# A change to a kernel

A Trainium2 kernel in Tile for eight cores. Each change is traced through the code before it is run; then its result is given, and at the end why.

## The inputs

From the reference program:

~~~python
D_MODEL = 1024
BATCH = 1
SEQ = 1024
DEPTH = 1
GRID_W = 64
CTX_LEN = 256
EPS = 1e-6
ROPE_THETA = 10000.0
Q_BLOCK = 128
BRANCH_WIDTH = D_MODEL // 2
N_BRANCH = 3
DA_HEADS = 4
DA_V_DIM = BRANCH_WIDTH // DA_HEADS
DA_QK_DIM = DA_V_DIM // 2
POOL_WINDOWS = (2, 4, 8, 16)
POOL_GROUPS = 4
POOL_GROUP = BRANCH_WIDTH // POOL_GROUPS
WA_HEAD_DIM = 64
WA_HEADS = BRANCH_WIDTH // WA_HEAD_DIM
WA_KV_HEADS = 2
WA_GROUP = WA_HEADS // WA_KV_HEADS
WA_WINDOW = 128
WA_BLOCK = 128
D_FF = ((8 * D_MODEL + 3 * 256 - 1) // (3 * 256)) * 256
IN_SPLITS = (
    DA_HEADS * 2 * DA_QK_DIM,
    DA_HEADS * 2 * DA_QK_DIM,
    DA_HEADS * DA_V_DIM,
    BRANCH_WIDTH,
    WA_HEADS * WA_HEAD_DIM,
    WA_KV_HEADS * WA_HEAD_DIM,
    WA_KV_HEADS * WA_HEAD_DIM,
    N_BRANCH * D_MODEL,
)
kernel_name = 'hybrid_diffattn_pool_swa_adaln_block'
_drawn_inputs = setup_float32
def setup_float32(seed: int = 0) -> dict:
    key = jax.random.key(0)
    ks = jax.random.split(key, 17)
    def nrm(k, shape, s):
        return jax.random.normal(k, shape, jnp.float32) * s
    return {
        'x': nrm(ks[0], (BATCH, SEQ, D_MODEL), 1.0),
        'c': nrm(ks[1], (BATCH, D_MODEL), 1.0),
        'ctx': nrm(ks[2], (BATCH, CTX_LEN, D_MODEL), 1.0),
        'c_ctx': nrm(ks[3], (D_MODEL,), 1.0),
        'w_ada': nrm(ks[4], (DEPTH, D_MODEL, 6 * D_MODEL), 0.5 * D_MODEL ** -0.5),
        'b_ada': nrm(ks[5], (DEPTH, 6 * D_MODEL), 0.02),
        'norm_g': 1.0 + nrm(ks[6], (DEPTH, 4, D_MODEL), 0.02),
        'w_in': nrm(ks[7], (DEPTH, D_MODEL, IN_WIDTH), D_MODEL ** -0.5),
        'da_lambda': nrm(ks[8], (DEPTH, 4, DA_QK_DIM), 0.1),
        'da_subln_g': 1.0 + nrm(ks[9], (DEPTH, DA_V_DIM), 0.02),
        'pool_w': nrm(ks[10], (DEPTH, POOL_GROUPS, POOL_GROUP, POOL_GROUP), POOL_GROUP ** -0.5),
        'pool_scale': 1.0 + nrm(ks[11], (DEPTH, BRANCH_WIDTH), 0.02),
        'wa_sink': nrm(ks[12], (DEPTH, WA_HEADS), 0.5),
        'w_branch': nrm(ks[13], (DEPTH, N_BRANCH, BRANCH_WIDTH, D_MODEL), BRANCH_WIDTH ** -0.5),
        'w_out': nrm(ks[14], (DEPTH, D_MODEL, D_MODEL), D_MODEL ** -0.5),
        'w_ffn_in': nrm(ks[15], (DEPTH, D_MODEL, 2 * D_FF), D_MODEL ** -0.5),
        'w_ffn_out': nrm(ks[16], (DEPTH, D_FF, D_MODEL), D_FF ** -0.5),
    }
def setup_float32(seed=0):
    import zlib
    import numpy as np
    out = dict(_drawn_inputs(seed))
    spreads = {}
    factors = {'norm_g': 4.145, 'da_lambda': 5.024, 'da_subln_g': 8.0, 'pool_scale': 8.0, 'wa_sink': 8.0}
    for name, (base, spread) in spreads.items():
        noise = np.random.default_rng([zlib.crc32(name.encode()), seed]).standard_normal(out[name].shape)
        drawn = base * np.exp(spread * noise) if base else spread * noise
        out[name] = jnp.asarray(drawn.astype(out[name].dtype))
    for name, factor in factors.items():
        out[name] = (out[name] * factor).astype(out[name].dtype)
    return out
def setup_inputs():
    return {k: jnp.asarray(v).astype(jnp.bfloat16) for k, v in setup_float32(0).items()}
~~~

## The kernel

This version passes the check below. Parts that the changes do not touch are left out, as marked.

~~~python
import math
import numpy as np
import concourse.bass as bass
from concourse import mybir
from concourse.libnrt import (
    PhysicalAddress,
    get_dma_mask_from_physical,
    logical_to_physical_core_id,
)
BF = mybir.dt.bfloat16
F32 = mybir.dt.float32
AL = mybir.AluOpType
AF = mybir.ActivationFunctionType
AX = mybir.AxisListType
POOL = mybir.EngineType.Pool
PE = mybir.EngineType.PE
SP = mybir.EngineType.SP
GROUPS = [list(range(8))]
NEG = -1.0e30
EPS = 1e-6
def input_shard_spec():
    return {
        "w_branch": (None, None, None, "hbm"),
        "w_out": (None, "hbm", None),
        "w_ffn_out": (None, "hbm", None),
        "pool_w": (None, "hbm", None, None),
        "pool_scale": (None, "hbm"),
        "wa_sink": (None, "hbm"),
    }
def _bf16(a):
    import ml_dtypes
    return np.ascontiguousarray(a).astype(ml_dtypes.bfloat16)
def _tables():
    ident = np.eye(128, dtype=np.float32)
    perm = np.zeros((128, 128), np.float32)
# ... lines 36 to 43 left out
    sn = np.sin(ang)[:, p].T.reshape(128, 8, 128)
    rope = np.zeros((8, 128, 2, 2, 128), np.float32)
    q = np.arange(128)[:, None]
    j = np.arange(128)[None, :]
    before = np.where(j >= q, 0.0, NEG)
    after = np.where(j <= q, 0.0, NEG)
    full = np.full((128, 128), NEG)
    mask = np.zeros((8, 128, 2, 2, 128), np.float32)
    pm = np.zeros((8, 128, 2, 2, 256), np.float32)
    ph = np.zeros((8, 16, 2, 256), np.float32)
    for r in range(8):
        pr, s = r // 2, r % 2
        for i, t in enumerate((r, r ^ 1)):
            rope[r, :, 0, i] = cs[:, t]
            rope[r, :, 1, i] = sn[:, t]
            if t % 2 == 0:
                mask[r, :, i, 0] = after
                mask[r, :, i, 1] = full if pr == 0 else before
            else:
                mask[r, :, i, 0] = before
                mask[r, :, i, 1] = full if pr == 3 else after
        for gi in range(2):
            w = (2, 4, 8, 16)[2 * s + gi]
            for o in range(256):
                rel = o ^ (128 * s)
                t = pr * 256 + o
                lo, hi = max(t - w // 2, 0), min(t + w - w // 2, 1024)
                for src in range(lo, hi):
                    k = src - pr * 256
                    v = 1.0 / (hi - lo)
                    if 0 <= k < 256:
                        pm[r, k % 128, (k // 128) ^ s, gi, rel] += v
                    elif k < 0:
                        ph[r, k + 8, gi, rel] += v
                    else:
                        ph[r, 8 + k - 256, gi, rel] += v
                pm[r, o % 128, (o // 128) ^ s, gi, rel] -= 1.0
    return ident, perm, rope.reshape(8, 128, 2, 256), mask.reshape(8, 128, 2, 256), pm, ph
def kernel(tc, ins, outs):
    nc = tc.nc
    with (
        tc.sbuf_pool(name="big", bufs=1) as sb,
        tc.sbuf_pool(name="wk", bufs=2) as wk,
        tc.psum_pool(name="ps", bufs=2) as ps,
        tc.manual_schedule(),
    ):
        _body(tc, nc, ins, outs, sb, wk, ps)
def _peer(arm, rank):
    phys = logical_to_physical_core_id(arm.logical - arm.logical % 8 + rank)
    pa = PhysicalAddress.from_phys(phys)
    mask = get_dma_mask_from_physical(arm.pa.phys, pa.phys)
    return pa, mask
def _body(tc, nc, ins, outs, sb, wk, ps):
    ident_np, perm_np, rope_np, mask_np, pm_np, ph_np = _tables()
    d_ident = nc.inline_tensor(_bf16(ident_np), name="c_ident")
    d_perm = nc.inline_tensor(_bf16(perm_np), name="c_perm")
    d_rope = nc.inline_tensor(_bf16(rope_np), name="c_rope")
    d_mask = nc.inline_tensor(_bf16(mask_np), name="c_mask")
    d_pm = nc.inline_tensor(_bf16(pm_np), name="c_pm")
    d_ph = nc.inline_tensor(_bf16(ph_np), name="c_ph")
    scr = nc.dram_tensor("scr", [16, 128], BF)
    def T(shape, dt, name, pool=sb, **kw):
        return pool.tile(shape, dt, name=name, **kw)
    def pS(name):
        return ps.tile([128, 1024], F32, name=name, tag="S")
    def pW(name, dt=F32):
        return ps.tile([128, 512 if dt == F32 else 1024], dt, name=name, tag="w", bufs=4)
    mod1 = T([128, 8, 2, 2], F32, "mod1")
    mod2 = T([128, 8, 4], F32, "mod2")
    kk = T([128, 4, 3, 320], BF, "kk")
    vv = T([128, 4, 2, 320], BF, "vv")
    vc = T([128, 2, 320], BF, "vc")
    yT = T([128, 2, 2, 6, 128], BF, "yT")
    mixr = T([128, 1024], BF, "mixr")
    h2T = T([128, 2, 8, 128], BF, "h2T")
    ffr = T([128, 1024], BF, "ffr")
    fin = T([128, 1024], BF, "fin")
    gat = nc.dram_tensor("gat", [2, 8, 128, 512], BF)
    ident = T([128, 128], BF, "ident")
    perm = T([128, 128], BF, "perm")
    crow = T([16, 128], BF, "crow")
    rows = T([68, 128], BF, "rows")
# ... lines 126 to 129 left out
    W1 = sb.tile([128, 8, 1408], BF, name="W1", tag="W1")
# ... lines 131 to 133 left out
    Wo = Wbo[:, 6144:10240].rearrange("p (k f) -> p k f", k=4)
    rope = T([128, 2, 256], BF, "rope")
    mask = T([128, 2, 256], BF, "mask")
    pm = T([128, 2, 2, 256], BF, "pm")
    ph = T([16, 2, 256], BF, "ph")
    poolw = T([128, 2, 128], BF, "poolw")
    g13 = T([128, 2, 1024], BF, "g13")
    gsub = T([128, 128], BF, "gsub")
    lamv = T([128, 4, 64], BF, "lamv")
    sink = T([128, 4], BF, "sink")
    CK, CV, CVW, CKW, CU, CQ, CQW = 0, 256, 512, 576, 640, 896, 1152
    w_in = ins["w_in"][0].rearrange("(k p) f -> p k f", p=128)
    w_ada = ins["w_ada"][0].rearrange("(k p) f -> p k f", p=128)
    w_fi = ins["w_ffn_in"][0].rearrange("(k p) f -> p k f", p=128)
    ld = nc.sync.dma_start
    nc.scalar.dma_start(out=crow[0:8, :], in_=ins["c"][0].rearrange("(k p) -> k p", p=128))
    nc.scalar.dma_start(out=crow[8:16, :], in_=ins["c_ctx"].rearrange("(k p) -> k p", p=128))
    pid = nc.sync.partition_id()
    par = pid % 2
    pair = pid // 2
    def load_cols(dst_off, n, base, step):
        ld(out=W1[:, :, dst_off : dst_off + n], in_=w_in[:, :, bass.ds(par * step + base, n)])
    n_after = [0]
    def after(src):
        i = n_after[0]
        n_after[0] += 1
        ld(out=scr[i : i + 1, 0:1], in_=src)
    ld(out=wa1[:], in_=w_ada[:, :, bass.ds(pid * 256, 256)])
    ld(out=ident[:], in_=d_ident[:, :])
    ld(out=xC[0:64, :], in_=ins["ctx"][0, bass.ds(pair * 64, 64), :])
    ld(out=xC[64:72, :], in_=ins["x"][0, bass.ds((pair * 256 + 1016) % 1024, 8), :])
    ld(out=xC[72:80, :], in_=ins["x"][0, bass.ds((pair * 256 + 256) % 1024, 8), :])
    ld(out=xA[:, 0, :], in_=ins["x"][0, bass.ds(pid * 128, 128), :])
    ld(out=xA[:, 1, :], in_=ins["x"][0, bass.ds(pair * 256 + (128 - par * 128), 128), :])
    load_cols(CK, 256, 512, 256)
    ld(out=rows[0:48, :], in_=ins["b_ada"][0].rearrange("(k p) -> k p", p=128))
    ld(out=rows[48:56, :], in_=ins["norm_g"][0, 0].rearrange("(k p) -> k p", p=128))
    ld(out=rows[56:64, :], in_=ins["norm_g"][0, 2].rearrange("(k p) -> k p", p=128))
    ld(out=rows[64:66, :], in_=ins["pool_scale"][0].rearrange("(k p) -> k p", p=128))
    ld(out=rows[66:68, :], in_=ins["pool_scale"][0].rearrange("(k p) -> k p", p=128))
    load_cols(CKW, 64, 2560, 64)
    ld(out=perm[:], in_=d_perm[:, :])
    ld(out=rope[:], in_=d_rope[bass.ds(pid, 1)].rearrange("a p b c -> (a p) b c"))
    load_cols(CV, 256, 1024, 256)
    load_cols(CVW, 64, 2688, 64)
    load_cols(CQ, 256, 0, 256)
    load_cols(CQW, 256, 2048, 256)
    load_cols(CU, 256, 1536, 256)
    ld(out=pm[:], in_=d_pm[bass.ds(pid, 1)].rearrange("a p b c d -> (a p) b c d"))
    ld(out=ph[:], in_=d_ph[bass.ds(pid, 1)].rearrange("a p b c -> (a p) b c"))
    ld(out=poolw[:], in_=ins["pool_w"][0].rearrange("g c d -> c g d"))
    ld(out=lamv[:], in_=ins["da_lambda"].broadcast_to([128, 4, 64]))
    ld(out=sink[:], in_=ins["wa_sink"].broadcast_to([128, 4]))
    ld(out=gsub[:], in_=ins["da_subln_g"].broadcast_to([128, 128]))
    ld(out=mask[:], in_=d_mask[bass.ds(pid, 1)].rearrange("a p b c -> (a p) b c"))
    nhalf = T([128, 1], F32, "nhalf")
    nc.vector.memset(nhalf[:], -0.5)
    zero = T([128, 512], BF, "zero")
    nc.vector.memset(zero[:], 0.0)
    def warm(n):
        pz = pW("pz")
        for _ in range(n):
            nc.tensor.matmul(pz[:], zero[:, 0:128], zero[:], start=True, stop=True)
    def rsqrt(out, ss, scale, eps, rowsq=None, n=128):
        t = T([128, 1], F32, "rs_t", wk, bufs=4)
        if rowsq is None:
            nc.vector.tensor_scalar(out=t[0:n], in0=ss, scalar1=scale, scalar2=eps, op0=AL.mult, op1=AL.add)
        else:
            nc.vector.scalar_tensor_tensor(out=t[0:n], in0=ss, scalar=scale, in1=rowsq, op0=AL.mult, op1=AL.add)
        nc.gpsimd.tensor_tensor(out=out, in0=t[0:n], in1=nhalf[0:n], op=AL.pow)
    with tc.collective(
        replica_groups=GROUPS,
        shared_outs=[mod1[:], mod2[:], kk[:], vv[:], vc[:], yT[:], mixr[:], h2T[:], ffr[:], gat[:, :, :, :]],
        sems=14,
    ) as cc:
        (s_a1, s_a2, s_k, s_v, s_y1, s_yO, s_yP, s_m, s_h, s_f0, s_f1, s_o0, s_o1, _) = cc.sems
        def send_partner(pairs, sem, acq):
            for arm in tc.SwitchCoreId([POOL], n=128):
                pa, m = _peer(arm, (arm.logical % 8) ^ 1)
                for dst, src in pairs:
                    cc.remote_dma(dst, src, remote_sem=sem, pid=pa.pnc, routing_id=pa.rid, dma_engine_mask=m)
            cc.wait_inc(sem, 16 * len(pairs), acquire=acq, expected_ns=1800)
        ct = T([16, 128], F32, "ct")
        nc.scalar.activation(out=ct[:], in_=crow[:], func=AF.Tanh, scale=0.5)
        cs_ = T([16, 128], BF, "cs_")
        nc.vector.scalar_tensor_tensor(out=ct[:], in0=ct[:], scalar=1.0, in1=crow[:], op0=AL.add, op1=AL.mult)
        nc.vector.tensor_scalar_mul(out=cs_[:], in0=ct[:], scalar1=0.5)
        warm(6)
        pc = pW("pc", BF)
        nc.tensor.transpose(pc[:, 0:16], cs_[:], ident[0:16, 0:16])
        sc = T([128, 8, 2], BF, "sc")
        nc.vector.tensor_copy(out=sc[:], in_=pc[:, 0:16].rearrange("p (c k) -> p k c", c=2))
        warm(3)
        pa1 = pW("pa1")
        for i in range(2):
            for k in range(8):
                nc.tensor.matmul(pa1[:, 2 * i : 2 * i + 2], wa1[:, k, i * 128 : i * 128 + 128], sc[:, k, :], start=(k == 0), stop=(k == 7))
        m1 = T([128, 2, 2], F32, "m1")
        nc.vector.tensor_copy(out=m1[:], in_=pa1[:, 0:4].rearrange("p (i c) -> p i c", i=2))
        inc = cc.remote_dma_broadcast_einops(mod1[:], m1[:], remote_sem=s_a1, repeat="R p a c -> S p R a c")
        cc.wait_inc(s_a1, inc, acquire=[mod1[:]])
        warm(4)
        pxs = [pW("px%d" % j, BF) for j in range(4)]
        xns = {}
        rss = {}
        def stats(t):
            n = 128 if t < 2 else 80
            src = xA[:, t, :] if t < 2 else xC[:, :]
            ss = [T([128, 1], F32, "sx%d%d" % (t, i)) for i in range(2)]
            j0 = T([128, 512], BF, "junkh", wk)
            nc.scalar.activation(out=j0[0:n], in_=src[:, 0:512], func=AF.Square, accum_out=ss[0][0:n])
            j1 = T([128, 512], BF, "junkv", wk, bufs=1)
            nc.vector.tensor_tensor_reduce(out=j1[0:n], in0=src[:, 512:1024], in1=src[:, 512:1024], op0=AL.mult, op1=AL.add, scale=1.0, scalar=0.0, accum_out=ss[1][0:n])
            q_ = T([128, 1], F32, "rs_u", wk)
            nc.vector.tensor_scalar(out=q_[0:n], in0=ss[0][0:n], scalar1=1.0 / 1024, scalar2=EPS, op0=AL.mult, op1=AL.add)
            rss[t] = T([128, 1], F32, "rsx%d" % t)
            rsqrt(rss[t][0:n], ss[1][0:n], 1.0 / 1024, 0.0, rowsq=q_[0:n], n=n)
        def scaled(t):
            n = 128 if t < 2 else 80
            src = xA[:, t, :] if t < 2 else xC[:, :]
            xn = T([128, 1024], BF, "xn", wk)
            nc.vector.tensor_scalar_mul(out=xn[0:n], in0=src, scalar1=rss[t][0:n])
            lo = (80, 208, 0)[t]
            for k in range(8):
                nc.tensor.transpose(pxs[k // 2][:, (k % 2) * 336 + lo : (k % 2) * 336 + lo + n], xn[0:n, k * 128 : k * 128 + 128], ident[0:n, 0:n])
        stats(2)
        stats(0)
        scaled(2)
        stats(1)
        scaled(0)
        pr_ = ps.tile([128, 2048], BF, name="pr_", tag="S")
        nc.tensor.transpose(pr_[:, 0:68], rows[:], ident[0:68, 0:68])
        cT = T([128, 68], F32, "cT")
        nc.vector.tensor_copy(out=cT[:], in_=pr_[:, 0:68])
        scaled(1)
        m1v = mod1[:].rearrange("p r a c -> p (r a) c")
        gs = T([128, 8, 2], F32, "gs")
        sh = T([128, 8, 2], F32, "sh")
        def bc(o):
            return cT[:, o : o + 8].unsqueeze(2).broadcast_to([128, 8, 2])
        nc.vector.tensor_add(out=sh[:], in0=m1v[:, 0:8, :], in1=bc(0))
        nc.vector.scalar_tensor_tensor(out=gs[:], in0=m1v[:, 8:16, :], scalar=1.0, in1=bc(8), op0=AL.add, op1=AL.add)
        nc.vector.tensor_mul(out=gs[:], in0=gs[:], in1=bc(48))
        hT = T([128, 8, 336], BF, "hT")
        for j in (0, 2, 1, 3):
            for k in (2 * j, 2 * j + 1):
                for lo, hi, c in ((64, 336, 0), (0, 64, 1)):
                    src = pxs[j][:, (k % 2) * 336 + lo : (k % 2) * 336 + hi]
                    if j in (0, 1):
                        nc.vector.tensor_scalar(out=hT[:, k, lo:hi], in0=src, scalar1=gs[:, k, c : c + 1], scalar2=sh[:, k, c : c + 1], op0=AL.mult, op1=AL.add)
                    else:
                        nc.scalar.activation(out=hT[:, k, lo:hi], in_=src, func=AF.Identity, scale=gs[:, k, c : c + 1], bias=sh[:, k, c : c + 1])
        KO = (0, 1, 4, 5, 2, 3, 6, 7)
        HX = slice(80, 336)
        def roped_a(psrc, dst=None):
            raw = T([128, 256], BF, "raw", wk)
            if dst is None:
                nc.scalar.copy(out=raw[:], in_=psrc[:, 0:256])
            else:
                nc.scalar.copy(out=raw[:], in_=psrc[:, 80:336])
                nc.scalar.copy(out=dst[:, 256:320], in_=psrc[:, 0:64])
            return raw
        def roped_b(dst, raw):
            pp = pW("pp")
            nc.tensor.matmul(pp[:, 0:256], perm[:], raw[:], start=True, stop=True)
            t1 = T([128, 256], BF, "t1", wk)
            nc.vector.tensor_mul(out=t1[:], in0=raw[:], in1=rope[:, 0, :])
            t2 = T([128, 256], BF, "t2", wk)
            nc.vector.tensor_mul(out=t2[:], in0=pp[:, 0:256], in1=rope[:, 1, :])
            nc.vector.tensor_add(out=dst[:, 0:256], in0=t1[:], in1=t2[:])
        todo = []
        def flush():
            while todo:
                roped_b(*todo.pop(0))
        kwd = T([128, 8, 128], BF, "kwd")
        for c in range(2):
            nc.gpsimd.tensor_copy(out=kwd[:, :, c * 64 : c * 64 + 64], in_=W1[:, :, CKW : CKW + 64])
        for h in range(3):
            pk = pW("pk")
            for i, k in enumerate(KO):
                w_ = W1[:, k, CK + h * 128 : CK + h * 128 + 128] if h < 2 else kwd[:, k, :]
                nc.tensor.matmul(pk[:, 0:336], w_, hT[:, k, :], start=(i == 0), stop=(i == 7))
                if i == 3:
                    flush()
            todo.append((kk[:, 0, h, :], roped_a(pk, kk[:, 0, h, :])))
        def slots(arm):
            r = arm.logical % 8
            for d in (1, 2, 3):
                pa, m = _peer(arm, (r + 2 * d) % 8)
                yield (4 - d if r % 2 == 0 else d), dict(pid=pa.pnc, routing_id=pa.rid, dma_engine_mask=m)
        for t in range(3):
            n = 128 if t < 2 else 64
            vlo = (80, 208, 0)[t]
            pv = pW("pv")
            for k in range(8):
                nc.tensor.matmul(pv[0:n, 0:320], hT[:, k, vlo : vlo + n], W1[:, k, CV : CV + 320], start=(k == 0), stop=(k == 7))
                if k == 2:
                    flush()
            if t < 2:
                nc.vector.tensor_copy(out=vv[:, 0, t, :], in_=pv[:, 0:320])
# ... lines 334 to 346 left out
        after(kk[0:1, 0, 2, 0:1])
        ld(out=wa2[:], in_=w_ada[:, :, bass.ds(pid * 512 + 2048, 512)])
        after(vc[0:1, 0, 0:1])
        for b in range(3):
            ld(out=Wg[:, :, b, :], in_=w_in[:, :, bass.ds(par * 512 + (2816 + b * 1024), 512)])
        ld(out=g13[:, 0, :], in_=ins["norm_g"][0, 1:2, :].broadcast_to([128, 1024]))
        ld(out=g13[:, 1, :], in_=ins["norm_g"][0, 3:4, :].broadcast_to([128, 1024]))
# ... lines 354 to 357 left out
        ld(out=Wo, in_=ins["w_out"][0].rearrange("(k p) f -> p k f", p=128))
        fillers = []
        def fill(n=1):
            for _ in range(n):
                if fillers:
                    fillers.pop(0)()
        qT = T([128, 2, 256], BF, "qT")
        qwT = T([128, 2, 256], BF, "qwT")
        u = T([128, 3, 256], BF, "u")
        def q_unit(dst, col):
            pq = pW("pq")
            for k in range(8):
                nc.tensor.matmul(pq[:, 0:256], W1[:, k, col : col + 128], hT[:, k, HX], start=(k == 0), stop=(k == 7))
                if k == 3:
                    flush()
            todo.append((dst, roped_a(pq)))
        def u_unit(t):
            n = 128 if t < 2 else 16
            lo = (80, 208, 64)[t]
            pu = pW("pu")
            for k in range(8):
                nc.tensor.matmul(pu[0:n, 0:256], hT[:, k, lo : lo + n], W1[:, k, CU : CU + 256], start=(k == 0), stop=(k == 7))
                if k == 3:
                    flush()
            nc.scalar.copy(out=u[0:n, t, :], in_=pu[0:n, 0:256])
# ... lines 383 to 391 left out
        def ada2():
            pa2 = pW("pa2")
            for i in range(4):
                for k in range(8):
                    nc.tensor.matmul(pa2[:, i : i + 1], wa2[:, k, i * 128 : i * 128 + 128], sc[:, k, 0:1], start=(k == 0), stop=(k == 7))
            m2 = T([128, 4], F32, "m2")
            nc.vector.tensor_copy(out=m2[:], in_=pa2[:, 0:4])
            inc = cc.remote_dma_broadcast_einops(mod2[:], m2[:], remote_sem=s_a2, repeat="R p a -> S p R a")
            cc.wait_inc(s_a2, inc, acquire=[mod2[:]])
        def ada2_post():
            nc.vector.tensor_add(out=mt[:], in0=mod2[:].rearrange("p r a -> p (r a)"), in1=cT[:, 16:48])
            nc.vector.scalar_tensor_tensor(out=gs2[:], in0=mt[:, 16:24], scalar=1.0, in1=cT[:, 56:64], op0=AL.add, op1=AL.mult)
            nc.vector.tensor_copy(out=mtb[:], in_=mt[:])
        pls = {}
        def pool_unit(gi):
            pp = pW("ppool")
            for t in range(2):
                nc.tensor.matmul(pp[:, 0:256], u[:, t, gi * 128 : gi * 128 + 128], pm[:, t, gi, :], start=(t == 0), stop=False)
            nc.tensor.matmul(pp[:, 0:256], u[0:16, 2, gi * 128 : gi * 128 + 128], ph[:, gi, :], start=False, stop=True)
            pls[gi] = pl = T([128, 256], BF, "pl", wk)
            nc.vector.tensor_copy(out=pl[:], in_=pp[:, 0:256])
        def pool_unit2(gi):
            py = pW("py")
            nc.tensor.matmul(py[:, 0:256], poolw[:, gi, :], pls[gi][:], start=True, stop=True)
            nc.vector.tensor_scalar_mul(
                out=yT[:, 0, :, 2 + gi, :], in0=py[:, 0:256].rearrange("p (t n) -> p t n", t=2), scalar1=cT[:, 64 + gi : 65 + gi]
            )
        def pool_a():
            pool_unit(0)
            pool_unit(1)
            ada2()
            pool_unit2(0)
            pool_unit2(1)
        lp = T([128, 64], F32, "lp")
        ls = T([128, 2], F32, "ls")
        for i in range(2):
            nc.vector.tensor_tensor_reduce(out=lp[:], in0=lamv[:, 2 * i, :], in1=lamv[:, 2 * i + 1, :], op0=AL.mult, op1=AL.add, scale=1.0, scalar=0.0, accum_out=ls[:, i : i + 1])
        le = T([128, 2], F32, "le")
        nc.scalar.activation(out=le[:], in_=ls[:], func=AF.Exp)
        nlam = T([128, 1], F32, "nlam")
        nc.vector.scalar_tensor_tensor(out=nlam[:], in0=le[:, 1:2], scalar=-0.2, in1=le[:, 0:1], op0=AL.add, op1=AL.subtract)
        nsink = T([128, 4], F32, "nsink")
        nc.vector.tensor_scalar_mul(out=nsink[:], in0=sink[:], scalar1=-1.0)
        gT = T([128, 4, 3, 256], BF, "gT")
        def gate_unit(b, dt_):
            def run():
                pg = pW("pg")
                for k in range(8):
                    nc.tensor.matmul(pg[:, 0:256], Wg[:, k, b, dt_ * 128 : dt_ * 128 + 128], hT[:, k, HX], start=(k == 0), stop=(k == 7))
                nc.scalar.activation(out=gT[:, dt_, b, :], in_=pg[:, 0:256], func=AF.Tanh, scale=0.5)
            return run
        gg = T([128, 2, 1024], BF, "gg")
        def gg_unit(i, hf):
            def run():
                c0 = (0, 24)[i]
                pg = pW("pgb")
                for k in range(4):
                    nc.tensor.matmul(pg[:, k * 128 : k * 128 + 128], mtb[:, c0 + hf * 4 + k : c0 + hf * 4 + k + 1].broadcast_to([128, 128]), ident[:], start=True, stop=True)
                nc.vector.tensor_mul(out=gg[:, i, hf * 512 : hf * 512 + 512], in0=pg[:], in1=g13[:, i, hf * 512 : hf * 512 + 512])
            return run
        late = T([128, 2, 1024], F32, "late", tag="e5")
        m01 = late[:, 0, :].rearrange("p (a n) -> p a n", a=4)
        x1 = late[:, 1, :]
        def merge01_unit(dt_):
            def run():
                pmg = pW("pmg")
                for b in range(2):
                    for kt in range(4):
                        nc.tensor.matmul(
                            pmg[:, b * 256 : b * 256 + 256], Wb[:, b, kt, dt_ * 128 : dt_ * 128 + 128],
                            yT[:, kt // 2, :, 2 * b + kt % 2, :], start=(kt == 0), stop=(kt == 3),
                        )
                mm = T([128, 512], F32, "mm", wk)
                nc.vector.scalar_tensor_tensor(out=mm[:], in0=gT[:, dt_, 0:2].rearrange("p b n -> p (b n)"), scalar=1.0, in1=pmg[:], op0=AL.add, op1=AL.mult)
                nc.gpsimd.tensor_add(out=m01[:, dt_, :], in0=mm[:, 0:256], in1=mm[:, 256:512])
            return run
        q_unit(qT[:, 0, :], CQ)
        flush()
        fillers.append(lambda: q_unit(qT[:, 1, :], CQ + 128))
        for h in range(2):
            fillers.append(lambda h=h: q_unit(qwT[:, h, :], CQW + h * 128))
        for t in range(3):
            fillers.append(lambda t=t: u_unit(t))
        fillers.append(pool_a)
        for b in range(3):
            for dt_ in range(4):
                fillers.append(gate_unit(b, dt_))
        fillers.append(ada2_post)
        for i in range(2):
            for hf in range(2):
                fillers.append(gg_unit(i, hf))
        pyts = {}
        class Item:
            pass
        def da_s(it, c):
            t, h = it.t, it.h
            if c == 0:
                it.sums = T([128, 2, 2], F32, "sums", wk)
                it.S, it.C, it.P = {}, {}, {}
            it.S[c], it.C[c] = pS("S%d" % c), pW("C%d" % c)
            q_ = qT[c * 64 : c * 64 + 64, h, t * 128 : t * 128 + 128]
            for j in range(2):
                nc.tensor.matmul(it.S[c][:, j * 512 : j * 512 + 512], q_, kk[c * 64 : c * 64 + 64, 2 * j : 2 * j + 2, h, 0:256], start=True, stop=True)
            nc.tensor.matmul(it.C[c][:, 0:256], q_, kk[c * 64 : c * 64 + 64, :, h, 256:320], start=True, stop=True)
        def da_exp(it, c):
            S, C = it.S[c], it.C[c]
            mx = T([128, 2], F32, "mx2", wk)
            nc.vector.tensor_reduce(out=mx[:, 0:1], in_=S[:], axis=AX.X, op=AL.max)
            nc.vector.tensor_reduce(out=mx[:, 1:2], in_=C[:, 0:256], axis=AX.X, op=AL.max)
            nm = T([128, 1], F32, "nm", wk)
            nc.vector.tensor_scalar(out=nm[:], in0=mx[:, 0:1], scalar1=mx[:, 1:2], scalar2=-0.125, op0=AL.max, op1=AL.mult)
            it.P[c] = P = T([128, 1280], BF, "Pd%d" % c, wk)
            nc.scalar.activation(out=P[:, 0:1024], in_=S[:], func=AF.Exp, bias=nm[:], scale=0.125, accum_out=it.sums[:, 0, c : c + 1])
            nc.scalar.activation(out=P[:, 1024:1280], in_=C[:, 0:256], func=AF.Exp, bias=nm[:], scale=0.125, accum_out=it.sums[:, 1, c : c + 1])
        def da_comb(it):
            it.s01 = s01 = T([128, 2], F32, "s01", wk)
            nc.vector.tensor_add(out=s01[:], in0=it.sums[:, 0, :], in1=it.sums[:, 1, :])
            cf = T([128, 1], F32, "cf", wk)
            nc.vector.reciprocal(out=cf[:], in_=s01[:, 1:2])
            nc.vector.scalar_tensor_tensor(out=cf[:], in0=s01[:, 0:1], scalar=cf[:], in1=nlam[:], op0=AL.mult, op1=AL.mult)
            it.s2 = s2 = T([128, 1], F32, "s2", wk)
            nc.vector.scalar_tensor_tensor(out=s2[:], in0=s01[:, 0:1], scalar=EPS, in1=s01[:, 0:1], op0=AL.mult, op1=AL.mult)
            it.a = T([128, 1280], BF, "a_", wk)
            for lo, hi in ((0, 640), (640, 1280)):
                nc.vector.tensor_scalar_mul(out=it.P[1][:, lo:hi], in0=it.P[1][:, lo:hi], scalar1=cf[:])
                nc.vector.tensor_add(out=it.a[:, lo:hi], in0=it.P[0][:, lo:hi], in1=it.P[1][:, lo:hi])
        def da_t(it):
            it.aT = T([128, 1280], BF, "aT", wk, bufs=1)
            for half in range(2):
                pt = pW("pt", BF)
                for c in range(5):
                    nc.tensor.transpose(pt[:, c * 128 : c * 128 + 128], it.a[:, (half * 5 + c) * 128 : (half * 5 + c) * 128 + 128], ident[:])
                nc.scalar.copy(out=it.aT[:, half * 640 : half * 640 + 640], in_=pt[:, 0:640])
        def da_pv(it):
            t, h = it.t, it.h
            it.po = po = pW("po")
            for c in range(10):
                v_ = vv[:, c // 2, c % 2, h * 128 : h * 128 + 128] if c < 8 else vc[:, c - 8, h * 128 : h * 128 + 128]
                nc.tensor.matmul(po[:, 0:128], it.aT[:, c * 128 : c * 128 + 128], v_, start=(c == 0), stop=(c == 9))
            it.ss = ss = T([128, 1], F32, "ss", wk)
            jk = T([128, 128], BF, "jk", wk)
            nc.scalar.activation(out=jk[:], in_=po[:, 0:128], func=AF.Square, accum_out=ss[:])
        def da_norm(it):
            it.rs = T([128, 1], F32, "rs", wk)
            rsqrt(it.rs[:], it.ss[:], 1.0 / 128, 0.0, rowsq=it.s2[:])
        def da_y(it):
            pyts[it.t, it.h] = pyt = T([128, 128], BF, "pyt%d%d" % (it.t, it.h))
            nc.vector.scalar_tensor_tensor(out=pyt[:], in0=it.po[:, 0:128], scalar=it.rs[:], in1=gsub[:], op0=AL.mult, op1=AL.mult)
        def da_out(t):
            py = pW("pyt", BF)
            for h in range(2):
                nc.tensor.transpose(py[:, h * 128 : h * 128 + 128], pyts[t, h][:], ident[:])
            nc.vector.tensor_scalar_mul(out=yT[:, 0, t, 0:2, :], in0=py[:, 0:256].rearrange("p (h n) -> p h n", h=2), scalar1=0.8)
# ... lines 545 to 547 left out
        def wa_scores(t, h):
            if h == 0:
                wst[t] = (T([128, 4], F32, "den", wk), T([128, 4], F32, "nmw", wk))
            den, nm = wst[t]
            hp = slice((h % 2) * 64, (h % 2) * 64 + 64)
            q_ = qwT[hp, h // 2, t * 128 : t * 128 + 128]
            S = pS("Sw")
            own, oth = t * 128, 128 - t * 128
            nc.tensor.matmul(S[:, 128:256], ident[:], mask[:, t, 0:128], start=True, stop=False)
            nc.tensor.matmul(S[:, 128:256], q_, kwA[hp, 0, oth : oth + 128], start=False, stop=True)
            nc.tensor.matmul(S[:, 704:832], ident[:], mask[:, t, 128:256], start=True, stop=False)
            nc.tensor.matmul(S[:, 704:832], q_, kwA[hp, 3 if t == 0 else 1, oth : oth + 128], start=False, stop=True)
            nc.tensor.matmul(S[:, 0:128], q_, kwA[hp, 0, own : own + 128], start=True, stop=True)
            nc.tensor.matmul(S[:, 256:320], q_, kwA[hp, 0, 256:320], start=True, stop=True)
            nc.tensor.matmul(S[:, 512:704], q_, kwA[hp, 1:4, 256:320], start=True, stop=True)
            Sv = S[:].rearrange("p (b c) -> p b c", b=2)[:, :, 0:320]
            mx = T([128, 1], F32, "mx", wk)
            nc.vector.tensor_reduce(out=mx[:], in_=Sv, axis=AX.XY, op=AL.max)
            nc.vector.scalar_tensor_tensor(out=nm[:, h : h + 1], in0=mx[:], scalar=-0.125, in1=nsink[:, h : h + 1], op0=AL.mult, op1=AL.min)
            P = T([128, 640], BF, "Pw", wk, bufs=3)
            nc.scalar.activation(out=P[:].rearrange("p (b c) -> p b c", b=2), in_=Sv, func=AF.Exp, bias=nm[:, h : h + 1], scale=0.125, accum_out=den[:, h : h + 1])
            return P
        wpo = {}
        def wa_apply(t, h, P):
            pt = pW("pt", BF)
            for c in range(5):
                nc.tensor.transpose(pt[:, c * 128 : c * 128 + 128], P[:, c * 128 : c * 128 + 128], ident[:])
            PT = T([128, 640], BF, "PTw", wk)
            if h % 2:
                nc.vector.tensor_copy(out=PT[:], in_=pt[:, 0:640])
            else:
                nc.scalar.copy(out=PT[:], in_=pt[:, 0:640])
            return PT
        def wa_pv(t, h, PT):
            if h == 0:
                wpo[t] = pW("po")
            po = wpo[t]
            vs = [vv[:, 0, t, 256:320], vv[:, 0, 1 - t, 256:320], vc[:, 0, 256:320], vc[:, 1, 256:320], vv[:, 3 if t == 0 else 1, 1 - t, 256:320]]
            for c in range(5):
                nc.tensor.matmul(po[:, h * 64 : h * 64 + 64], PT[:, c * 128 : c * 128 + 128], vs[c], start=(c == 0), stop=(c == 4))
        def wa_out(t):
            den, nm = wst[t]
            esk = T([128, 4], F32, "esk", wk)
            nc.vector.tensor_add(out=esk[:], in0=nm[:], in1=sink[:])
            nc.scalar.activation(out=esk[:], in_=esk[:], func=AF.Exp)
            nc.vector.tensor_add(out=den[:], in0=den[:], in1=esk[:])
            nc.vector.reciprocal(out=den[:], in_=den[:])
            nc.vector.tensor_tensor(
                out=ycs[t][:].rearrange("p (h e) -> p h e", h=4), in0=wpo[t][:, 0:256].rearrange("p (h e) -> p h e", h=4),
                in1=den[:].unsqueeze(2).broadcast_to([128, 4, 64]), op=AL.mult,
            )
        def wa_out2(t):
            py = pW("pyt", BF)
            for i in range(2):
                nc.tensor.transpose(py[:, i * 128 : i * 128 + 128], ycs[t][:, i * 128 : i * 128 + 128], ident[:])
            nc.vector.tensor_copy(out=yT[:, 0, t, 4:6, :], in_=py[:, 0:256].rearrange("p (i n) -> p i n", i=2))
        its = []
        for h in range(2):
            for t in range(2):
                it = Item()
                it.t, it.h = t, h
                its.append(it)
        da_s(its[0], 0)
        da_s(its[0], 1)
        prev = None
        for i, it in enumerate(its):
            if i:
                da_s(it, 1)
            da_exp(it, 0)
            if i == 0:
                da_exp(it, 1)
            fill(2)
            if i >= 2:
                da_y(its[i - 2])
            if prev:
                da_comb(prev)
                da_t(prev)
                da_exp(it, 1)
            if i < 3:
                da_s(its[i + 1], 0)
            fill(2)
            if prev:
                da_pv(prev)
                da_norm(prev)
            prev = it
        wa = [(t, h) for t in range(2) for h in range(4)]
        Ps = {0: wa_scores(*wa[0])}
        da_y(its[2])
        da_comb(prev)
        da_t(prev)
        fill(1)
        Ps[1] = wa_scores(*wa[1])
        da_pv(prev)
        da_norm(prev)
        da_out(0)
        PTs = {0: wa_apply(*wa[0], Ps.pop(0))}
        da_y(prev)
        for i in range(2, len(wa) + 2):
            if i < len(wa):
                Ps[i] = wa_scores(*wa[i])
            if i - 1 < len(wa):
                PTs[i - 1] = wa_apply(*wa[i - 1], Ps.pop(i - 1))
            if i == 2:
                da_out(1)
                send_partner([(yT[:, 1, 1 - t, 0:4, :], yT[:, 0, t, 0:4, :]) for t in range(2)], s_y1, [yT[:, 1, :, 0:4, :]])
                for dt_ in range(4):
                    fillers.append(merge01_unit(dt_))
            fill(1)
            wa_pv(*wa[i - 2], PTs.pop(i - 2))
            if wa[i - 2][1] == 3:
                wa_out(wa[i - 2][0])
            if i == 6:
                wa_out2(0)
                send_partner([(yT[:, 1, 1, 4:6, :], yT[:, 0, 0, 4:6, :])], s_yO, [yT[:, 1, 1, 4:6, :]])
        fill(20)
        wa_out2(1)
        send_partner([(yT[:, 1, 0, 4:6, :], yT[:, 0, 1, 4:6, :])], s_yP, [yT[:, 1, 0, 4:6, :]])
        mT = T([128, 4, 256], BF, "mT")
        def merge2(t):
            tt = slice(t * 128, t * 128 + 128)
            for half in range(2):
                dts = slice(2 * half, 2 * half + 2)
                pmg = pW("pmg2")
                for j in range(2):
                    for kt in range(4):
# ... lines 673 to 680 left out
        merge2(1)
        pmo = pS("pmo")
        for k in range(4):
            for hf in range(2):
                nc.tensor.matmul(pmo[:, hf * 512 : hf * 512 + 512], mT[:, k, 128:256], Wo[:, k, hf * 512 : hf * 512 + 512], start=(k == 0), stop=(k == 3))
        mixs = T([128, 1024], BF, "mixs", tag="snd")
        nc.scalar.copy(out=mixs[:, 0:512], in_=pmo[:, 0:512])
        nc.vector.tensor_copy(out=mixs[:, 512:1024], in_=pmo[:, 512:1024])
        send_partner([(mixr[:], mixs[:])], s_m, [mixr[:]])
        merge2(0)
        pmo = pS("pmo")
        for k in range(4):
            for hf in range(2):
                nc.tensor.matmul(pmo[:, hf * 512 : hf * 512 + 512], mT[:, k, 0:128], Wo[:, k, hf * 512 : hf * 512 + 512], start=(k == 0), stop=False)
        for hf in range(2):
            nc.tensor.matmul(pmo[:, hf * 512 : hf * 512 + 512], ident[:], mixr[:, hf * 512 : hf * 512 + 512], start=False, stop=True)
        H = [slice(0, 512), slice(512, 1024)]
        gated = T([128, 1024], F32, "gated", tag="e3")
        def sq_half(src, hf, ss):
            ss.append(T([128, 1], F32, "ssh%d" % hf, wk))
            junk = T([128, 512], BF, "junkh", wk)
            nc.scalar.activation(out=junk[:], in_=src, func=AF.Square, accum_out=ss[hf][:])
        def sq_rs(ss, scale, eps):
            t = T([128, 1], F32, "rs_u", wk)
            nc.vector.tensor_scalar(out=t[:], in0=ss[0][:], scalar1=scale, scalar2=eps, op0=AL.mult, op1=AL.add)
            rs = T([128, 1], F32, "rs", wk)
            rsqrt(rs[:], ss[1][:], scale, 0.0, rowsq=t[:])
            return rs
        ss = []
        for hf in range(2):
            sq_half(pmo[:, H[hf]], hf, ss)
            nc.vector.tensor_mul(out=gated[:, H[hf]], in0=pmo[:, H[hf]], in1=gg[:, 0, H[hf]])
        rs = sq_rs(ss, 1.0 / 1024, 4 * EPS)
        ss = []
# ... lines 715 to 718 left out
        xn = T([128, 1024], BF, "xn", wk)
# ... lines 720 to 733 left out
        def ff_in(pf, f, lo, hi):
            a, b = lo // 128, (hi + 127) // 128
            for hf in range(2):
                for k in range(8):
                    nc.tensor.matmul(pf[:, hf * 256 + lo : hf * 256 + hi], Wf[hf][:, k, f * 128 : f * 128 + 128], h2T[:, a:b, k, :], start=(k == 0), stop=(k == 7))
        def ff_act(pf, f):
            th = T([128, 256], BF, "th", wk)
            nc.scalar.activation(out=th[:], in_=pf[:, 0:256], func=AF.Tanh, scale=0.5)
            sg = T([128, 256], F32, "sg", wk)
            nc.vector.scalar_tensor_tensor(out=sg[:], in0=th[:], scalar=1.0, in1=pf[:, 0:256], op0=AL.add, op1=AL.mult)
            nc.vector.tensor_mul(out=actT[:, f, :], in0=sg[:], in1=pf[:, 256:512])
# ... lines 745 to 772 left out
        ss = []
# ... lines 774 to 803 left out
~~~

## The check

Each version is built for the chip and then run in the instruction-level simulator with its race detector on. The run must end, and the outputs must be finite and agree with the reference within bounds. A version can fail by a data race, a semaphore race, a deadlock, NaN or inf, wrong values, a read of memory that it has not written, or a refusal by the build. The simulator fills memory that was never written with NaN and refuses most reads of bytes that still belong to an earlier tile. Tile gives a tile its slot at its first write; tiles of one tag take their slots in the order in which the code first writes them, while other ready work may be reordered; a deadlock over slots is found when the kernel is built.

## Change 1, to the kernel above

~~~diff
--- before.py
+++ after.py
@@ -102,6 +102,7 @@
     d_pm = nc.inline_tensor(_bf16(pm_np), name="c_pm")
     d_ph = nc.inline_tensor(_bf16(ph_np), name="c_ph")
     scr = nc.dram_tensor("scr", [16, 128], BF)
+    scrf = nc.dram_tensor("scrf", [1, 1], F32)
     def T(shape, dt, name, pool=sb, **kw):
         return pool.tile(shape, dt, name=name, **kw)
     def pS(name):
@@ -165,27 +166,11 @@
     ld(out=xC[72:80, :], in_=ins["x"][0, bass.ds((pair * 256 + 256) % 1024, 8), :])
     ld(out=xA[:, 0, :], in_=ins["x"][0, bass.ds(pid * 128, 128), :])
     ld(out=xA[:, 1, :], in_=ins["x"][0, bass.ds(pair * 256 + (128 - par * 128), 128), :])
-    load_cols(CK, 256, 512, 256)
     ld(out=rows[0:48, :], in_=ins["b_ada"][0].rearrange("(k p) -> k p", p=128))
     ld(out=rows[48:56, :], in_=ins["norm_g"][0, 0].rearrange("(k p) -> k p", p=128))
     ld(out=rows[56:64, :], in_=ins["norm_g"][0, 2].rearrange("(k p) -> k p", p=128))
     ld(out=rows[64:66, :], in_=ins["pool_scale"][0].rearrange("(k p) -> k p", p=128))
     ld(out=rows[66:68, :], in_=ins["pool_scale"][0].rearrange("(k p) -> k p", p=128))
-    load_cols(CKW, 64, 2560, 64)
-    ld(out=perm[:], in_=d_perm[:, :])
-    ld(out=rope[:], in_=d_rope[bass.ds(pid, 1)].rearrange("a p b c -> (a p) b c"))
-    load_cols(CV, 256, 1024, 256)
-    load_cols(CVW, 64, 2688, 64)
-    load_cols(CQ, 256, 0, 256)
-    load_cols(CQW, 256, 2048, 256)
-    load_cols(CU, 256, 1536, 256)
-    ld(out=pm[:], in_=d_pm[bass.ds(pid, 1)].rearrange("a p b c d -> (a p) b c d"))
-    ld(out=ph[:], in_=d_ph[bass.ds(pid, 1)].rearrange("a p b c -> (a p) b c"))
-    ld(out=poolw[:], in_=ins["pool_w"][0].rearrange("g c d -> c g d"))
-    ld(out=lamv[:], in_=ins["da_lambda"].broadcast_to([128, 4, 64]))
-    ld(out=sink[:], in_=ins["wa_sink"].broadcast_to([128, 4]))
-    ld(out=gsub[:], in_=ins["da_subln_g"].broadcast_to([128, 128]))
-    ld(out=mask[:], in_=d_mask[bass.ds(pid, 1)].rearrange("a p b c -> (a p) b c"))
     nhalf = T([128, 1], F32, "nhalf")
     nc.vector.memset(nhalf[:], -0.5)
     zero = T([128, 512], BF, "zero")
@@ -223,13 +208,30 @@
         nc.tensor.transpose(pc[:, 0:16], cs_[:], ident[0:16, 0:16])
         sc = T([128, 8, 2], BF, "sc")
         nc.vector.tensor_copy(out=sc[:], in_=pc[:, 0:16].rearrange("p (c k) -> p k c", c=2))
-        warm(3)
+        warm(1)
         pa1 = pW("pa1")
         for i in range(2):
             for k in range(8):
                 nc.tensor.matmul(pa1[:, 2 * i : 2 * i + 2], wa1[:, k, i * 128 : i * 128 + 128], sc[:, k, :], start=(k == 0), stop=(k == 7))
         m1 = T([128, 2, 2], F32, "m1")
         nc.vector.tensor_copy(out=m1[:], in_=pa1[:, 0:4].rearrange("p (i c) -> p i c", i=2))
+        ld(out=scrf[:, :], in_=m1[0:1, 0, 0:1])
+        load_cols(CK, 256, 512, 256)
+        load_cols(CKW, 64, 2560, 64)
+        ld(out=perm[:], in_=d_perm[:, :])
+        ld(out=rope[:], in_=d_rope[bass.ds(pid, 1)].rearrange("a p b c -> (a p) b c"))
+        load_cols(CV, 256, 1024, 256)
+        load_cols(CVW, 64, 2688, 64)
+        load_cols(CQ, 256, 0, 256)
+        load_cols(CQW, 256, 2048, 256)
+        load_cols(CU, 256, 1536, 256)
+        ld(out=pm[:], in_=d_pm[bass.ds(pid, 1)].rearrange("a p b c d -> (a p) b c d"))
+        ld(out=ph[:], in_=d_ph[bass.ds(pid, 1)].rearrange("a p b c -> (a p) b c"))
+        ld(out=poolw[:], in_=ins["pool_w"][0].rearrange("g c d -> c g d"))
+        ld(out=lamv[:], in_=ins["da_lambda"].broadcast_to([128, 4, 64]))
+        ld(out=sink[:], in_=ins["wa_sink"].broadcast_to([128, 4]))
+        ld(out=gsub[:], in_=ins["da_subln_g"].broadcast_to([128, 128]))
+        ld(out=mask[:], in_=d_mask[bass.ds(pid, 1)].rearrange("a p b c -> (a p) b c"))
         inc = cc.remote_dma_broadcast_einops(mod1[:], m1[:], remote_sem=s_a1, repeat="R p a c -> S p R a c")
         cc.wait_inc(s_a1, inc, acquire=[mod1[:]])
         warm(4)
@@ -239,14 +241,19 @@
         def stats(t):
             n = 128 if t < 2 else 80
             src = xA[:, t, :] if t < 2 else xC[:, :]
+            rss[t] = T([128, 1], F32, "rsx%d" % t)
             ss = [T([128, 1], F32, "sx%d%d" % (t, i)) for i in range(2)]
+            if t == 2:
+                j0 = T([128, 1024], BF, "xn", wk)
+                nc.scalar.activation(out=j0[0:n], in_=src, func=AF.Square, accum_out=ss[0][0:n])
+                rsqrt(rss[t][0:n], ss[0][0:n], 1.0 / 1024, EPS, n=n)
+                return
             j0 = T([128, 512], BF, "junkh", wk)
             nc.scalar.activation(out=j0[0:n], in_=src[:, 0:512], func=AF.Square, accum_out=ss[0][0:n])
             j1 = T([128, 512], BF, "junkv", wk, bufs=1)
             nc.vector.tensor_tensor_reduce(out=j1[0:n], in0=src[:, 512:1024], in1=src[:, 512:1024], op0=AL.mult, op1=AL.add, scale=1.0, scalar=0.0, accum_out=ss[1][0:n])
             q_ = T([128, 1], F32, "rs_u", wk)
             nc.vector.tensor_scalar(out=q_[0:n], in0=ss[0][0:n], scalar1=1.0 / 1024, scalar2=EPS, op0=AL.mult, op1=AL.add)
-            rss[t] = T([128, 1], F32, "rsx%d" % t)
             rsqrt(rss[t][0:n], ss[1][0:n], 1.0 / 1024, 0.0, rowsq=q_[0:n], n=n)
         def scaled(t):
             n = 128 if t < 2 else 80
@@ -260,11 +267,13 @@
         stats(0)
         scaled(2)
         stats(1)
-        scaled(0)
         pr_ = ps.tile([128, 2048], BF, name="pr_", tag="S")
         nc.tensor.transpose(pr_[:, 0:68], rows[:], ident[0:68, 0:68])
         cT = T([128, 68], F32, "cT")
-        nc.vector.tensor_copy(out=cT[:], in_=pr_[:, 0:68])
+        nc.scalar.copy(out=cT[:], in_=pr_[:, 0:68])
+        warm(1)
+        scaled(0)
+        warm(1)
         scaled(1)
         m1v = mod1[:].rearrange("p r a c -> p (r a) c")
         gs = T([128, 8, 2], F32, "gs")
@@ -275,15 +284,16 @@
         nc.vector.scalar_tensor_tensor(out=gs[:], in0=m1v[:, 8:16, :], scalar=1.0, in1=bc(8), op0=AL.add, op1=AL.add)
         nc.vector.tensor_mul(out=gs[:], in0=gs[:], in1=bc(48))
         hT = T([128, 8, 336], BF, "hT")
-        for j in (0, 2, 1, 3):
-            for k in (2 * j, 2 * j + 1):
+        for k in (0, 7, 1, 6, 2, 5, 3, 4):
+            j = k // 2
+            if True:
                 for lo, hi, c in ((64, 336, 0), (0, 64, 1)):
                     src = pxs[j][:, (k % 2) * 336 + lo : (k % 2) * 336 + hi]
-                    if j in (0, 1):
+                    if k < 5:
                         nc.vector.tensor_scalar(out=hT[:, k, lo:hi], in0=src, scalar1=gs[:, k, c : c + 1], scalar2=sh[:, k, c : c + 1], op0=AL.mult, op1=AL.add)
                     else:
                         nc.scalar.activation(out=hT[:, k, lo:hi], in_=src, func=AF.Identity, scale=gs[:, k, c : c + 1], bias=sh[:, k, c : c + 1])
-        KO = (0, 1, 4, 5, 2, 3, 6, 7)
+        KO = (0, 7, 1, 2, 6, 3, 5, 4)
         HX = slice(80, 336)
         def roped_a(psrc, dst=None):
             raw = T([128, 256], BF, "raw", wk)
@@ -465,11 +475,10 @@
                 nc.vector.scalar_tensor_tensor(out=mm[:], in0=gT[:, dt_, 0:2].rearrange("p b n -> p (b n)"), scalar=1.0, in1=pmg[:], op0=AL.add, op1=AL.mult)
                 nc.gpsimd.tensor_add(out=m01[:, dt_, :], in0=mm[:, 0:256], in1=mm[:, 256:512])
             return run
-        q_unit(qT[:, 0, :], CQ)
-        flush()
-        fillers.append(lambda: q_unit(qT[:, 1, :], CQ + 128))
         for h in range(2):
-            fillers.append(lambda h=h: q_unit(qwT[:, h, :], CQW + h * 128))
+            q_unit(qT[:, h, :], CQ + h * 128)
+        for h in range(2):
+            q_unit(qwT[:, h, :], CQW + h * 128)
         for t in range(3):
             fillers.append(lambda t=t: u_unit(t))
         fillers.append(pool_a)
@@ -608,46 +617,54 @@
                 it.t, it.h = t, h
                 its.append(it)
         da_s(its[0], 0)
+        flush()
         da_s(its[0], 1)
         prev = None
         for i, it in enumerate(its):
             if i:
                 da_s(it, 1)
+            if i == 0:
+                fill(1)
             da_exp(it, 0)
+            if i >= 2:
+                da_norm(its[i - 2])
+            fill(1)
             if i == 0:
                 da_exp(it, 1)
-            fill(2)
-            if i >= 2:
-                da_y(its[i - 2])
+            fill(1)
             if prev:
                 da_comb(prev)
                 da_t(prev)
+            if i >= 2:
+                da_y(its[i - 2])
+            if i:
                 da_exp(it, 1)
             if i < 3:
                 da_s(its[i + 1], 0)
             fill(2)
             if prev:
                 da_pv(prev)
-                da_norm(prev)
             prev = it
         wa = [(t, h) for t in range(2) for h in range(4)]
         Ps = {0: wa_scores(*wa[0])}
-        da_y(its[2])
+        da_norm(its[2])
         da_comb(prev)
         da_t(prev)
+        da_y(its[2])
         fill(1)
         Ps[1] = wa_scores(*wa[1])
         da_pv(prev)
-        da_norm(prev)
         da_out(0)
         PTs = {0: wa_apply(*wa[0], Ps.pop(0))}
-        da_y(prev)
+        da_norm(prev)
         for i in range(2, len(wa) + 2):
             if i < len(wa):
                 Ps[i] = wa_scores(*wa[i])
             if i - 1 < len(wa):
                 PTs[i - 1] = wa_apply(*wa[i - 1], Ps.pop(i - 1))
             if i == 2:
+                da_y(prev)
+            if i == 3:
                 da_out(1)
                 send_partner([(yT[:, 1, 1 - t, 0:4, :], yT[:, 0, t, 0:4, :]) for t in range(2)], s_y1, [yT[:, 1, :, 0:4, :]])
                 for dt_ in range(4):
~~~

### Trace

1. Hunks in order.
 - `scrf`, a DRAM [1, 1] F32.
 - Sixteen `ld` lines leave the preamble.
 - `warm(3)` becomes `warm(1)`; after `m1` come `ld(out=scrf[:, :], in_=m1[0:1, 0, 0:1])` and the sixteen loads.
 - `stats(2)` becomes one Square over 1024 columns into a tile of tag "xn" (wk, 2 slots).
 - The `cT` copy moves to ScalarE; `warm(1)` stands before `scaled(0)` and before `scaled(1)` (tag "w", 4 banks).
 - The evacuation of `pxs` into `hT` is split at `k < 5`; `KO` changes.
 - All four q units run before the attention; the fillers fall from 24 to 21.
 - `flush`, `fill`, `da_norm`, `da_y` and `da_out(1)` move.

2. `scrf`. Source and destination are both [1, 1] F32, with no cast, so a sync-queue DMA can carry it. `m1` is written by `nc.vector.tensor_copy(out=m1[:]...)` one line earlier. Nothing reads `scrf`. The broadcast that follows only reads `m1`.

3. Moved loads. Can sync wait on something that needs a load behind it? `m1` needs `wa1`, `sc`, `ident` and `crow`. `wa1` and `ident` are issued before the gate, and `crow` goes by the scalar queue. `rows`, `xA` and `xC` also stay ahead. Of the moved names, `W1` is first read by the `kwd` copy, `perm` and `rope` in `roped_b`, `pm` and `ph` in `pool_unit`, `lamv` at `lp`, `sink` at `nsink`, `gsub` in `da_y`, and `mask` in `wa_scores`. Each comes after its load in the text, and Tile derives the waits from that. No cycle.

4. `stats(2)`, n = 80. `src` is [80, 1024], `j0[0:n]` is [80, 1024] bf16, and the accumulator is `ss[0][0:n]` in F32. `rsqrt(..., n=n)` takes the `rowsq is None` branch: scale and eps through `tensor_scalar`, then `pow` on GpSimd, all in SBUF. The value is mean + EPS, the same quantity as before. `ss[1]` is neither written nor read there. `rss[2]` is written before `scaled(2)` reads it. Tag "xn": `j0` takes slot 1, `scaled(2)` slot 2, `scaled(0)` reuses slot 1 once the Square ends, and `scaled(1)` reuses slot 2 after eight transposes already ahead on TensorE. Closed.

5. `nc.scalar.copy(out=cT[:], in_=pr_[:, 0:68])` reads bf16 PSUM and writes F32 SBUF. The Trainium skill's PSUM page lets ScalarE read PSUM at any dtype. `pr_` has tag "S", 2 slots, both free here.

6. The warm calls. Tag "w" has `bufs=4`. `scaled(2)` writes `pxs[k // 2]` for k = 0..7, so px0 to px3 take all four slots. Then `warm(1)` makes a fifth tile, `pz`. Which release can serve it? px0 is released after its last reader, the `hT` evacuation, which needs the transposes of `scaled(0)` and `scaled(1)`. Those stand after the `pz` matmul in the text. If TensorE is held to text order here, this is a cycle: `pz` waits for px0, px0 for `hT`, `hT` for `scaled(1)`, and `scaled(1)` sits behind `pz`.

7. Does that order bind? The stated slot rule fixes the order of first writes within one tag and lets other ready work be reordered. The transposes of `scaled(0)` and `scaled(1)` are not first writes: px0 to px3 have their slots. They need only xn, `ident` and `rss`, none of which depends on `pz`. They may pass the waiting matmul. After evacuation px0 is released, the first `pz` gets a slot, the second follows, and then `pk`. The first-write order px, pz, pz, pk can be met. What weighs against this is `tc.manual_schedule()`, whose effect on a TensorE instruction waiting for a slot is not printed. If it pins text order, the build reports the cycle of step 6. This stays the main risk.

8. Evacuation. Order 0, 7, 1, 6, 2, 5, 3, 4: VectorE takes 0, 1, 2, 3, 4 and ScalarE 7, 6, 5. Banks: px0 {0, 1} VectorE, px1 {2, 3} VectorE, px3 {6, 7} ScalarE, and px2 {4, 5} is read by both. The Trainium skill's PSUM page counts two readers of one bank as a collision. Does anything order k = 5 and k = 4? Tile serializes any same-bank pair of two engines within one tensor, and k = 5 precedes k = 4 in the text, so VectorE waits. That is two reads of one tile and no cycle, since ScalarE's k = 5 needs nothing from k = 4. `KO` holds 0, 7, 1, 2, 6, 3, 5, 4: every index once, and `start` and `stop` follow i.

9. q units. Trip 1 writes the qT[0] raw tile and flushes whatever was pending; trip 2 flushes qT[0]; trip 3 qT[1]; trip 4 qwT[0]. qwT[1] remains and goes in the `flush()` after `da_s(its[0], 0)`. That `da_s` reads `qT[0:64, 0, 0:128]`, already roped. Live raw tiles stay at two. `qwT[1]` is first read in `wa_scores` for h = 2.

10. Fillers. i = 0 runs 1 + 1 + 1 + 2 = 5: three u units, `pool_a`, one gate. `pool_a` finds u complete. i = 1..3 run 4 each, 17 in all. `ada2_post` is the 17th, after `ada2`. One more makes 18, and i = 2 of the wa loop makes 19. At i = 3 four merge units queue behind two gg units and run at i = 5 to 8. They read `yT` halves sent at i = 3, and `gT` and `mtb` are complete.

11. Norm and y moves, with i = 2. `da_pv(its[0])` ran at i = 1, so `ss` and `po` exist. `da_norm(its[0])` reads `ss` and `s2` before `da_comb(its[1])`, whose own `s2` is the second of two. `po` stays until `da_y`, now after `da_t(prev)`. Tag "w" at that point: po0 and C1 held, C0 freed by `da_exp(it, 0)`, fillers transient, so two slots serve `pt`. Each `pt` is freed by its ScalarE copy, which does not depend on `da_y`. i = 3 is the same.

12. Tail. `da_norm(its[2])`, then `da_t`, then `da_y(its[2])` before `da_out(0)`, which needs items 0 and 2. `da_norm(prev)` precedes `da_y(prev)` at i = 2, before the first `wa_pv`, and `da_out(1)` follows at i = 3, before the `s_y1` send. All cores keep one sending order. Tag "S": `da_s(its[i + 1], 0)` still follows `da_exp(it, 1)`, so at most two live.

13. Weighing. Values, semaphores and PSUM sharing close on printed lines. The riskiest new access is the `pz` matmul after px0 to px3 fill tag "w". It closes only because the transposes of `scaled(0)` and `scaled(1)` already own their slots and may go first. Were text order enforced, a build-time deadlock would be met first. By the stated rule, a pass is the more probable outcome, with deadlock the clear alternative.

Verdict before the run: it passes the check (chance of passing: 57 in 100).

### Result

The version deadlocked.

~~~text
concourse.bass_interp.DeadlockException: Deadlock detected!
Tile pz_269 (needed by I-270, InstMatmult from kernel.py::181) is waiting for a slot of tag 'w' of pool 'ps' (bufs=4); all of that tag's slots are held by px0_219, px1_220, px2_221, px3_222.
If the tiles on a line above must be live at the same time, raise bufs= for their tag or give some of them another tag.
Core 0, ins I-273, InstMatmult from kernel.py::265 deadlocked waiting for instruction I-270, InstMatmult from kernel.py::181 to start in instruction I-273
Core 0, ins I-274, InstMatmult from kernel.py::265 deadlocked waiting for instruction I-273, InstMatmult from kernel.py::265 to start in instruction I-274
Core 0, ins I-275, InstMatmult from kernel.py::265 deadlocked waiting for instruction I-274, InstMatmult from kernel.py::265 to start in instruction I-275
Core 0, ins I-282, InstMatmult from kernel.py::181 deadlocked waiting for instruction I-280, InstMatmult from kernel.py::265 to start in instruction I-282
Core 0, ins I-282, InstMatmult from kernel.py::181 deadlocked waiting for instruction I-270, InstMatmult from kernels/tile_own_6
~~~

## Trying a fix

Step 6 found this fault. Tile pz_269, needed by I-270 at kernel.py::181, waits while px0_219 to px3_222 hold all four "w" slots, and the line-265 transposes I-273 and I-274 queue behind it. I-282 is the second such warm matmul; both need banks outside "w".

~~~diff
--- before.py
+++ after.py
@@ -176,8 +176,8 @@
     zero = T([128, 512], BF, "zero")
     nc.vector.memset(zero[:], 0.0)
-    def warm(n):
-        pz = pW("pz")
+    def warm(n, wide=False):
+        pz = pS("pzs") if wide else pW("pz")
         for _ in range(n):
-            nc.tensor.matmul(pz[:], zero[:, 0:128], zero[:], start=True, stop=True)
+            nc.tensor.matmul(pz[:, 0:512], zero[:, 0:128], zero[:], start=True, stop=True)
     def rsqrt(out, ss, scale, eps, rowsq=None, n=128):
         t = T([128, 1], F32, "rs_t", wk, bufs=4)
@@ -272,7 +272,7 @@
         cT = T([128, 68], F32, "cT")
         nc.scalar.copy(out=cT[:], in_=pr_[:, 0:68])
-        warm(1)
+        warm(1, wide=True)
         scaled(0)
-        warm(1)
+        warm(1, wide=True)
         scaled(1)
         m1v = mod1[:].rearrange("p r a c -> p (r a) c")
~~~

Tag "S" has two slots and only `pr_` precedes the two warm tiles, so the first takes the free slot and the second needs only `pr_` copied to `cT` or the first matmul ended. Neither depends on later TensorE work. The tile size and the PSUM total stay the same, and the output fills one bank. The remaining risk is a second fault in the moved attention steps or in left-out lines; the slot counts there close on printed code. Chance of passing: 86 in 100.

The patched version passed the check.

The run confirms that the patched version passes, though it was not run on a chip. It does not test either warm site alone, nor the moved loads and reordered attention steps one by one. The patch cures the fault for the check: both warm matmuls stay, and no hunk of the change is given up. `warm(6)`, `warm(1)` before `pa1` and `warm(4)` precede the first px write and need no mend.

## Why change 1 failed

Under the code's `tc.manual_schedule()`, TensorE keeps text order even when an instruction waits only for a slot; the message shows this with its "to start" lines. A new tile is therefore safe only if some slot of its tag can be released without later work on the same engine. Before the change no fifth "w" tile was written between `scaled(2)` and the `hT` evacuation, and `pr_` there carries `tag="S"`.

On a chip. The build stops while the instructions are being ordered, so no program exists and nothing reaches a chip.

The trace in hindsight. Step 7 went wrong. Step 6 had written out the whole cycle; step 7 dismissed it with "They may pass the waiting matmul." That took the allowance that other ready work may be reordered as a promise for one engine's queue, although `tc.manual_schedule()` is printed in `kernel` and step 7 itself named it as the thing weighing against.

Step 13 repeated the error by closing the risk on the reordering and calling a pass more probable. Step 10's count holds: 5 + 12 = 17 fillers run in the attention loop, and after three u units, `pool_a` and twelve gates the 17th is `ada2_post`. The trace named no second fault, and the patched version shows none at this check.

To carry over. When a change writes a new tile of a tag whose slots are all held, under `tc.manual_schedule()`, check whether some holder can be released without an instruction later on the same engine. If none can, count it as a deadlock and do not rely on reordering.
